# A change to a kernel

A Trainium2 kernel in raw Bass. Each change is traced through the code before it is run; then its result is given, and at the end why.

## The inputs

From the reference program:

~~~python
D_MODEL = 2048
BATCH = 1
SEQ = 256
DEPTH = 1
DEC_BATCH = 8
DEC_SEQ = 4
PAST_LEN = 2048
PAGE_SIZE = 128
MIX_WIDTH = D_MODEL
A_WIDTH = MIX_WIDTH // 2
A_GROUPS = 8
A_GROUP_DIM = A_WIDTH // A_GROUPS
A_CHUNK = 128
B_HEADS = 8
B_KEY_DIM = (MIX_WIDTH - A_WIDTH) // B_HEADS
B_VAL_DIM = B_KEY_DIM
B_WIDTH = B_HEADS * B_VAL_DIM
CONV_W = 4
CONV_DIM = 2 * B_HEADS * B_KEY_DIM + B_WIDTH
DN_CHUNK = 64
IN_DIM = 2 * A_WIDTH + CONV_DIM + B_WIDTH + 2 * B_HEADS
N_GROUPS = 4
EXPERTS_PER_GROUP = 8
N_EXPERTS = N_GROUPS * EXPERTS_PER_GROUP
TOP_K = 2
D_EXPERT = D_MODEL // 4
MOE_BLOCK = 128
PLE_DIM = 256
EPS = 1e-6
kernel_name = "hymba_chunkmlp_gdn_hmoe_ple_step"
~~~

The reference program's inputs, by name, type and shape:

~~~text
x_prompt: float32 [1, 256, 2048]
x_sample: float32 [8, 4, 2048]
state_conv: float32 [1, 8, 3, 3072]
state_delta: float32 [1, 8, 8, 128, 128]
p_prompt: float32 [1, 1, 256, 256]
p_sample: float32 [1, 8, 4, 256]
g_mix: float32 [1, 2048]
w_in: float32 [1, 2048, 6160]
w_s: float32 [1, 8, 128, 128]
b_s: float32 [1, 8, 128]
g_v: float32 [1, 8, 128]
conv_w: float32 [1, 4, 3072]
a_log: float32 [1, 8]
dt_bias: float32 [1, 8]
g_out: float32 [1, 128]
w_out: float32 [1, 2048, 2048]
g_ffn: float32 [1, 2048]
w_group: float32 [1, 2048, 4]
b_group: float32 [1, 4]
w_router: float32 [1, 2048, 32]
b_router: float32 [1, 32]
w_gate: float32 [1, 32, 2048, 512]
w_up: float32 [1, 32, 2048, 512]
w_down: float32 [1, 32, 512, 2048]
g_ple: float32 [1, 2048]
w_ple_gate: float32 [1, 2048, 2048]
w_ple: float32 [1, 256, 2048]
g_final: float32 [2048]
~~~

## The kernel

This version passes the check below. Parts that the changes do not touch are left out, as marked.

~~~python
from contextlib import ExitStack
import numpy as np
import concourse.bass as bass
from concourse import mybir
F32 = mybir.dt.float32
I32 = mybir.dt.int32
ALU = mybir.AluOpType
ACT = mybir.ActivationFunctionType
AX = mybir.AxisListType.X
P = 128
D_MODEL = 2048
KT = D_MODEL // P
PROMPT = 256
SEQS, SEQ_LEN = 8, 4
SAMPLE = SEQS * SEQ_LEN
TOK = PROMPT + SAMPLE
TILES = ((0, 128), (128, 128), (256, SAMPLE))
HEADS = 8
WIDTH = 1024
# ... lines 20 to 23 left out
RAW = PAD + PROMPT + SEQS * SROW
S_AT = PAD + PROMPT
LEVELS = 7
EXPERTS, GROUPS, PER_GROUP = 32, 4, 8
D_EXP = 512
CAP = 64
PAIRS = EXPERTS // 2
MAX_ROUNDS = -(-TOK // CAP)
PLE = 256
EPS = 1e-6
SLOTS, SLOT = 12, 2048
PIECES = 6
Q, K, V, VA, U, Z = range(PIECES)
MOE_SLOT = 16 % SLOTS
RING_BASE = [(HEADS if s < PIECES else 0) + (2 if s < MOE_SLOT else 1) for s in range(SLOTS)]
TAIL_SLOTS = SLOTS - 2
# ... lines 40 to 45 stand in the diff
    row, col = a[:, None], a[None, :]
    same = (row // SEQ_LEN) == (col // SEQ_LEN)
    parts = [("ident", row == col), ("triu", row <= col), ("before", row < col), ("ones", row >= 0 * col),
             ("causal", row >= col), ("strict", row > col),
             ("low0", (row % 2 == 1) & (col == row - 1))]
    for lev in range(LEVELS):
        b = 1 << lev
        parts.append((f"mt{lev}", (col // b % 2 == 1) & (row // b == col // b - 1)))
    parts += [("iota", np.broadcast_to(np.arange(CAP)[None, :], (P, CAP))),
              ("iota99", np.broadcast_to(99 + np.arange(EXPERTS)[None, :], (P, EXPERTS))),
# ... lines 56 to 62 stand in the diff
        at += m.shape[1]
    return np.concatenate([m.astype(np.float32) for _, m in parts], axis=1)
N_CONST = _constants().shape[1]
AHEAD = 4
FILL = [15, 9, 12, 9] + [3, 2] * 5 + [2, 2] + [4, 4, 4, 4, 3]
# ... lines 68 to 71 left out
def tail_slot(c):
    return (MOE_SLOT + c % TAIL_SLOTS) % SLOTS
# ... lines 74 to 81 left out
def trunk(nc, d, o):
    ctx = ExitStack()
    with ctx:
        def sb(name, shape, dt=F32):
            return ctx.enter_context(nc.sbuf_tensor(name, shape, dt))
        def sem(name):
            return ctx.enter_context(nc.semaphore(name))
        def sems(*names):
            return {n: sem(n) for n in names}
# ... lines 91 to 93 left out
        hn = hb[:, :].rearrange("p (t d) -> p t d", t=3)
# ... lines 95 to 97 left out
        ps = ctx.enter_context(nc.psum_tensor("ps", [P, 8, 512], F32))
        def C(name, rows=P, cols=None):
            at, n = CONSTS[name]
            return cst[0:rows, at:at + (cols or n)]
        def slot(s):
            return ring[:, s * SLOT:(s + 1) * SLOT]
# ... lines 104 to 117 left out
        gT = sb("gT", [P, 3, KT])
        gJ = sb("gJ", [P, KT])
# ... lines 120 to 135 left out
        pre = sb("pre", [P, 8, 3, 8])
        ab = sb("ab", [P, 3, 16])
        more = sb("more", [P, 1152])
# ... lines 139 to 206 left out
        lnm, lns, lnr, lnq = (sb(n, [P, 3]) for n in ("lnm", "lns", "lnr", "lnq"))
        zero = sb("zero", [P, 1])
        eps = sb("eps", [P, 1])
        flat = mixT[:, :, :].rearrange("p k n -> p (k n)")
        wd = Carve((flat[:, D_MODEL:], KT * TOK - D_MODEL))
        lgT = more[0:GROUPS + EXPERTS, 3 * PLE:3 * PLE + TOK]
        lg = wd(3, GROUPS + EXPERTS)
        rt = wd(9, 3, EXPERTS)
        rc = wd(12, 3)
        asg = sb("asg", [P, 3, EXPERTS])
        rankm = sb("rankm", [P, 3, EXPERTS + 2])
        wt = sb("wt", [P, 3, EXPERTS + 2])
# ... lines 219 to 224 stand in the diff
        hx = we(2, 4, CAP)
        xT = we(KT, P)
        gu = we(2, D_EXP)
        sg = we(2, 4, CAP)
        Pm = we(3, 2 * CAP)
        WP = we(3, 2 * CAP)
        wpT = sb("wpT", [P, TOK])
        wf = Carve((flat, KT * TOK))
        sig = wf(4, 512)
        pin = more[:, 0:3 * PLE].rearrange("p (t n) -> p t n", t=3)
# ... lines 235 to 241 left out
        ring_in = [sem(f"ring_in{s}") for s in range(SLOTS)]
        ld = sems("ld_const", "ld_x0", "ld_x1", "ld_x2", "ld_small", "ld_route", "ld_conv")
        vec_chain, act_chain = sem("vec_chain"), sem("act_chain")
        outs = sem("outs")
        norm = sems("ss_zero", "rstd", "hnorm", "tile_T", "tile_out_v", "tile_out_a")
        dec = sems("prep_mm", "prep_v", "prep_a")
        E = sems("st_ld", "w_ld", "s0_ld", "st_T", "st_in", "vaT_T", "conv_r", "cs_r", "cs_T",
                 "cs_cp", "cs_st", "va_st", "s2_st", "sn_st", "qkv_r", "sq_r", "ss_mm", "qk_r", "tok_mm", "dd_r", "D_r",
                 "tok_cp", "A_r", "AT_mm", "QKT_r", "NT_r", "W_r", "dS_mm", "W_T", "WT_r", "Wrep", "WTs_r", "ln_d",
                 "ln_sq", "vn_r", "mixA_mm", "mixA_r", "uw_mm", "uw_cp", "WQ_r", "S1_mm", "S1_r", "SQ_mm", "wS_mm",
                 "vn1_r", "vnT_r", "vnTT", "Vm_r", "vns_r", "o_mm", "S2_r", "Sn_r", "os_p", "os_r", "osq_r", "oss_mm", "rn_r", "or_r",
                 "mixB_r")
        lev_mm, lev_cp, lev_x, lev_new = sem("lev_mm"), sem("lev_cp"), sem("lev_x"), sem("lev_new")
# ... lines 255 to 263 stand in the diff
        conv_in = d["state_conv"].rearrange("l b r n -> (l b r) n")
        s_in = d["state_delta"].rearrange("l b h k v -> (l h) k b v")
        w_out = d["w_out"].rearrange("l (k p) n -> p (l k) n", p=P)
        w_pg = d["w_ple_gate"].rearrange("l (k p) n -> p (l k) n", p=P)
# ... lines 268 to 279 left out
        block = ctx.enter_context(nc.Block())
        @block.sync
        def _(sp):
# ... lines 283 to 287 left out
            def load_piece(s, col):
                sp.dma_start(slot(s).rearrange("p (k n) -> p k n", k=KT),
                             w_in[:, :, bass.ds(col, P)]).then_inc(ring_in[s], 16)
            def load_state(cols):
                for s in range(3):
                    sp.dma_start(stt[0:SEQS * PAD, s, :], conv_in[:, bass.ds(cols[s], P)]).then_inc(E["st_ld"], 16)
# ... lines 294 to 300 left out
            def load_delta(h):
                sp.dma_start(Sold, s_in[bass.ds(h, 1)].rearrange("a k b v -> (a k) b v")).then_inc(E["s0_ld"], 16)
            for s in range(PIECES):
                load_piece(s, piece_col[s])
            sp.wait_ge(norm["tile_T"], KT)
# ... lines 306 to 311 left out
            def head(h, pieces, inputs):
                snap = (lambda v: v) if isinstance(h, int) else sp.snap
                c = [snap(h * P + s * WIDTH) for s in range(3)]
                c1 = [snap(h * P + (P + s * WIDTH)) for s in range(3)]
                h1 = snap(h + 1)
                def piece(i):
                    if i < pieces:
                        n, s = divmod(AHEAD + i, PIECES)
                        at = snap(h * PIECES + (AHEAD + i + 1))
                        col = snap(h * P + ((1 + n) * P + piece_col[s]))
# ... lines 322 to 326 left out
                sp.wait_ge(norm["tile_T"], KT)
                sp.wait_ge(E["cs_cp"], h1)
                for s in range(3):
                    sp.dma_start(cv_p[:, bass.ds(c[s], P)], csT[0:PAD, s, :]).then_inc(E["cs_st"], 16)
                    sp.dma_start(cv_s[:, bass.ds(c[s], P)], csT[PAD:PAD + SEQS * PAD, s, :]).then_inc(E["cs_st"], 16)
# ... lines 332 to 334 left out
                sp.dma_start(va_s[:, bass.ds(c[0], P)], vn[0:SAMPLE, 2, :]).then_inc(E["va_st"], 16)
# ... lines 336 to 341 left out
                sp.dma_start(sd_p[bass.ds(h, 1)].rearrange("a k v -> (a k) v"), S2).then_inc(E["s2_st"], 16)
                piece(4)
                sp.wait_ge(E["Sn_r"], h1)
                sp.dma_start(sd_s[bass.ds(h, 1)].rearrange("a k b v -> (a k) b v"), Snew).then_inc(E["sn_st"], 16)
# ... lines 346 to 352 left out
            for c in range(16):
# ... lines 354 to 363 left out
                else:
                    sp.wait_ge(G["out_used"], c - SLOTS + 1)
                sp.dma_start(slot(s).rearrange("p (k n) -> p k n", k=2),
                             w_out[:, 2 * kk:2 * kk + 2, half * 1024:(half + 1) * 1024]).then_inc(ring_in[s], 16)
            def expert_of(c):
                return c // 8 if c < 16 else (c - 16) % 2
            def expert_chunk(c, e):
                r = c % 8 if c < 16 else (c - 16) // 2
                if c < 16:
                    src = (w_gate, w_up)[r % 2][bass.ds(e, 1), r // 2]
                else:
                    src = w_down[bass.ds(e, 1), r]
                s = (MOE_SLOT + c) % SLOTS
                sp.dma_start(slot(s), src.rearrange("a p n -> (a p) n")).then_inc(ring_in[s], 16)
            def gate_chunk(c):
                half, kk = divmod(c, 8)
                sp.dma_start(slot(tail_slot(c)).rearrange("p (k n) -> p k n", k=2),
                             w_pg[:, 2 * kk:2 * kk + 2, half * 1024:(half + 1) * 1024]).then_inc(ring_in[tail_slot(c)], 16)
# ... lines 382 to 387 stand in the diff
                with sp.Fori(0, PAIRS - 1) as it:
                    for c in range(24):
                        e = sp.snap(it * 2 + ((0 if c < 12 else 2) + expert_of((c + 12) % 24)))
                        first_down = 16 - 12
                        if c != first_down + 1:
                            k = sp.snap(r * (24 * PAIRS) + it * 24 + (c + (2 if c == first_down else 1)))
                            sp.wait_ge(M["used"], k)
                        expert_chunk((c + 12) % 24, e)
                for c in range(SLOTS):
                    k = sp.snap(r * (24 * PAIRS) + (24 * (PAIRS - 1) + c + 1))
                    sp.wait_ge(M["used"], k)
                    expert_chunk(c + 12, EXPERTS - 2 + expert_of(c + 12))
                k = [sp.snap(r * (24 * PAIRS) + (24 * (PAIRS - 1) + 12 + c + 1)) for c in range(SLOTS)]
                with sp.If(sp.snap(r + 1) < rounds):
                    for c in range(SLOTS):
                        sp.wait_ge(M["used"], k[c])
                        expert_chunk(c, expert_of(c))
                with sp.Else():
                    for c in range(TAIL_SLOTS):
                        sp.wait_ge(M["used"], k[c])
                        gate_chunk(c)
                    sp.wait_ge(M["used"], k[SLOTS - 1])
# ... lines 410 to 414 left out
            sp.dma_start(gfin[:, :], d["g_final"].rearrange("(a n) -> a n", a=1).to_broadcast([P, D_MODEL])).then_inc(F["gf_in"], 16)
            sp.wait_ge(F["y_r"], 1)
            sp.dma_start(y_p[:, 0, :], y[0]).then_inc(outs, 16)
            sp.wait_ge(F["y1_r"], 1)
            sp.dma_start(y_p[:, 1, :], y[1]).then_inc(outs, 16)
# ... lines 420 to 425 stand in the diff
                return pe.matmul(out, lhsT, rhs, start=start, stop=stop)
            def tr(out, in_, n):
                return pe.transpose(out, in_, C("ident", n, n))
            def tile_transposes(ph, src, ks, banks):
                for k in ks:
                    if k >= len(banks):
                        at = k - len(banks)
                        pe.wait_ge(norm["tile_out_a" if at % 2 else "tile_out_v"], 8 * ph + at // 2 + 1)
                    for t, (off, n) in enumerate(TILES):
                        last = tr(ps[:, banks[k % len(banks)], off:off + n], src[0:n, t, k * P:(k + 1) * P], n)
                    last.then_inc(norm["tile_T"], 1)
            def transposed(ph):
                pe.wait_ge(norm["tile_out_v"], 8 * (ph + 1))
                pe.wait_ge(norm["tile_out_a"], 8 * (ph + 1))
            pe.wait_ge(ld["ld_const"], 16)
            pe.wait_ge(ld["ld_conv"], 16 * 4)
            tr(ps[:, 7, 0:96], cwr[:, :], 96)
            tr(ps[:, 7, 96:96 + 3 * KT], grow[:, :], 3 * KT).then_inc(dec["prep_mm"], 1)
            pe.wait_ge(dec["prep_v"], 1)
            pe.wait_ge(norm["hnorm"], 3)
            tile_transposes(0, hn, range(KT), range(8))
            transposed(0)
            class Projection:
                def __init__(self, pieces):
                    self.at, self.pieces = 0, pieces
                def go(self, n):
                    for _ in range(min(n, KT * len(self.pieces) - self.at)):
                        i, k = divmod(self.at, KT)
                        self.at += 1
                        s, landed, emptied = self.pieces[i]
                        if k == 0:
                            pe.wait_ge(ring_in[s], landed)
# ... lines 458 to 477 left out
            def head(h, fill):
# ... lines 479 to 517 left out
                mm(ps[:, 2, PROMPT:TOK], gcol[0:SAMPLE, 2, :], C("btriu", SAMPLE)).then_inc(E["tok_mm"], 1)
# ... lines 519 to 569 left out
                mm(ps[:, 6, PROMPT:TOK], kbg[0:SAMPLE, 2, :], XTs[0:SAMPLE, :]).then_inc(E["uw_mm"], 1)
# ... lines 571 to 584 left out
                pe.transpose(ps[0:SAMPLE, 5, 0:P], vnTs, C("ident")).then_inc(E["vnTT"], 1)
# ... lines 586 to 591 left out
                mm(ps[:, 4, PROMPT:TOK], vns[0:SAMPLE, :], QKTs[0:SAMPLE, :]).then_inc(E["o_mm"], 1)
# ... lines 593 to 608 left out
            def dense(src, in_sem, in_value, used, slot_of, half, between=None):
                for kk in range(8):
# ... lines 611 to 627 left out
                    last.then_inc(used, 1)
                    if between:
                        between(kk)
            def routed(k):
                if k == 0:
                    pe.wait_ge(G["smp_add"], 1)
# ... lines 634 to 637 left out
                if k:
                    pe.wait_ge(norm["tile_out_v" if k % 2 else "tile_out_a"], 8 + (k - 1) // 2 + 1)
                    return mm(ps[0:GROUPS + EXPERTS, 7, 0:TOK], wr[:, k - 1, :], hT[:, k - 1, :], k == 1, k == KT)
            for half in range(2):
                if half:
                    pe.wait_ge(G["out_add"], 1)
                    pe.wait_ge(G["smp_cp"], 1)
# ... lines 645 to 647 left out
            pe.wait_ge(G["out_add"], 2)
            pe.wait_ge(G["smp_add"], 2)
            for k in range(KT // 2, KT + 1):
                last = routed(k)
            last.then_inc(R["lgT_mm"], 1)
            pe.wait_ge(R["lgT_r"], 1)
            for t, (off, n) in enumerate(TILES):
                last = tr(ps[0:n, 0, t * 36:(t + 1) * 36], lgT[:, off:off + n], GROUPS + EXPERTS)
            last.then_inc(R["route_mm"], 1)
            pe.wait_ge(R["asg_r"], 1)
# ... lines 658 to 660 left out
            mm(ps[:, 1, 32:64], C("before"), a1, False, True)
            mm(ps[0:SAMPLE, 1, 64:96], C("ones", P, SAMPLE), a0, True, False)
            mm(ps[0:SAMPLE, 1, 64:96], C("ones", P, SAMPLE), a1, False, False)
            mm(ps[0:SAMPLE, 1, 64:96], C("before", SAMPLE, SAMPLE), a2, False, True)
# ... lines 665 to 764 stand in the diff
            pe.wait_ge(F["p_in"], 32)
            for t, (off, n) in enumerate(TILES):
                for k in range(2):
                    last = tr(ps[:, 5 + k, off:off + n], pin[0:n, t, k * P:(k + 1) * P], n)
            last.then_inc(F["pT_T"], 1)
            def embedding(half, kk):
# ... lines 771 to 776 left out
                c0 = half * 1024 + n * 512
                for t, (off, m) in enumerate(TILES):
# ... lines 779 to 792 left out
        def _(act):
            def f(out, in_, func=ACT.Copy, **kw):
                return act.activation(out, in_, func, **kw)
# ... lines 796 to 816 left out
            def tiles_out(ph, k0=0, k1=KT, banks=range(8)):
                for k in range(k0 + 1, k1, 2):
                    act.wait_ge(norm["tile_T"], KT * ph + k + 1)
                    f(hT[:, k, :], ps[:, banks[k % len(banks)], 0:TOK], scale=gT[:, ph, k:k + 1]).then_inc(norm["tile_out_a"], 1)
            act.wait_ge(norm["ss_zero"], 1)
# ... lines 822 to 834 left out
            def piece_out(s, this, before):
                bank = ps[:, s % 2, :]
# ... lines 837 to 971 left out
            for half in range(2):
                act.wait_ge(G["out_used"], 8 * (half + 1))
                if half:
                    act.wait_ge(G["smp_add"], 1)
                sample_copies(G["smp_cp"])
                if not half:
                    act.wait_ge(G["out_add"], 1)
                    act.wait_ge(G["smp_add"], 1)
# ... lines 980 to 985 left out
            act.wait_ge(G["out_add"], 2)
            act.wait_ge(G["smp_add"], 2)
            act.wait_ge(G["smp_cp"], 2)
# ... lines 989 to 993 left out
            act.wait_ge(R["lgT_mm"], 1)
            f(lgT, ps[0:GROUPS + EXPERTS, 7, 0:TOK]).then_inc(R["lgT_r"], 1)
            ac.wait()
            for t in range(3):
                last = f(rs2[:, t:t + 1], ss[:, t:t + 1], ACT.Ln, scale=1.0 / D_MODEL, bias=ln_b[:, t:t + 1])
            ac(last)
            ac.wait()
            f(rs2[:, :], rs2[:, :], ACT.Exp, scale=-0.5).then_inc(norm["rstd"], 1)
            act.wait_ge(norm["rstd"], 2)
            for t, (_, n) in enumerate(TILES):
                f(hn[0:n, t, :], x[0:n, t, :], scale=rs2[0:n, t:t + 1]).then_inc(norm["hnorm"], 1)
            act.wait_ge(R["route_in"], 1)
            f(rt[:, 1, :, 0:4], rt[:, 0, :, 0:4], ACT.Exp).then_inc(R["route_exp"], 1)
            act.wait_ge(R["route_in"], 2)
# ... lines 1008 to 1045 stand in the diff
            for k in range(2):
                last = f(pT[:, k, :], ps[:, 5 + k, 0:TOK])
            last.then_inc(F["pT_r"], 1)
            rms()
            act.wait_ge(norm["rstd"], 3)
            def gates(t):
                f(sig[:, 2 * t:2 * t + 2, :], ps[:, 2 * t:2 * t + 2, :], ACT.Sigmoid, scale=rs2[:, t:t + 1]).then_inc(F["sg_r"], 1)
            for half in range(2):
# ... lines 1054 to 1060 left out
                f(smp[0:SAMPLE, 0:2, :], smp[0:SAMPLE, 0:2, :], ACT.Sigmoid, scale=rs2[0:SAMPLE, 2:3]).then_inc(F["ssg_r"], 1)
            rms(lambda t: squares[t], lambda t: act.wait_ge(F["x_new"], 3 + t + 1))
            act.wait_ge(norm["rstd"], 4)
            act.wait_ge(F["xg_r"], 2)
            f(y[1], y[1], scale=rs2[:, 1:2]).then_inc(F["y1_r"], 1)
        @block.vector
        def _(v):
            ch = Chain(v, vec_chain)
            ts, tt, st, cp = v.tensor_scalar, v.tensor_tensor, v.scalar_tensor_tensor, v.tensor_copy
# ... lines 1070 to 1073 left out
            def normalised_rows():
                for t, (_, n) in enumerate(TILES):
                    ts(hn[0:n, t, :], x[0:n, t, :], rs2[0:n, t:t + 1], None, ALU.mult).then_inc(norm["hnorm"], 1)
            def tiles_out(ph, k0=0, k1=KT, banks=range(8)):
                for k in range(k0, k1, 2):
                    v.wait_ge(norm["tile_T"], KT * ph + k + 1)
                    ts(hT[:, k, :], ps[:, banks[k % len(banks)], 0:TOK], gT[:, ph, k:k + 1], None, ALU.mult).then_inc(norm["tile_out_v"], 1)
            v.memset(eps[:, :], EPS)
            v.memset(lnr[:, :], 1.0)
            v.memset(ss_a[:, :], 1.0)
            v.memset(ss[:, :], 1.0).then_inc(norm["ss_zero"], 1)
            v.memset(lnm[:, :], 0.0)
# ... lines 1086 to 1093 stand in the diff
            cp(gT[:, :, :], ps[:, 7, 96:144].rearrange("p (a k) -> p a k", a=3)).then_inc(dec["prep_v"], 1)
            v.wait_ge(dec["prep_v"], 1)
            for t in range(3):
                v.wait_ge(ld[f"ld_x{t}"], 16)
            v.wait_ge(norm["rstd"], 1)
# ... lines 1099 to 1102 left out
            cp(ab[:, 0:2, :], ps[:, 2, 0:32].rearrange("p (t c) -> p t c", t=2))
            ch(cp(ab[0:SAMPLE, 2, :], ps[0:SAMPLE, 2, 32:48]))
            ch.wait()
            for t in range(3):
                last = tt(pre[:, 1, t, :], ab[:, t, 0:HEADS], dtb[:, :], ALU.add)
            ch(last)
            ch.wait()
            st(out=pre[:, 2], in0=pre[:, 1], scalar=-1.0, in1=pre[:, 1], op0=ALU.mult, op1=ALU.max).then_inc(dec["prep_v"], 1)
# ... lines 1111 to 1129 left out
            tt(pre[0:SAMPLE, 7, 2], pre[0:SAMPLE, 6, 2], pre[0:SAMPLE, 5, 2], ALU.subtract).then_inc(dec["prep_v"], 1)
# ... lines 1131 to 1138 left out
            def head(h, loop):
# ... lines 1140 to 1155 left out
                cp(cs[:, :, PAD:].rearrange("p s (b c) -> p s b c", c=PAD), raw_s[:, :, :, SEQ_LEN:]).then_inc(E["cs_r"], 1)
# ... lines 1157 to 1294 left out
            for half in range(2):
                c0 = half * 1024
                v.wait_ge(G["out_used"], 8 * (half + 1))
                for t in range(2):
                    for n in range(2):
                        xs = x[:, t, c0 + n * 512:c0 + (n + 1) * 512]
                        last = tt(xs, xs, ps[:, 2 * t + n, :], ALU.add)
                last.then_inc(G["out_add"], 1)
                v.wait_ge(G["smp_cp"], half + 1)
                xs = x[0:SAMPLE, 2, c0:c0 + 1024].rearrange("p (n c) -> p n c", n=2)
                ch(tt(xs, xs, smp[0:SAMPLE, 0:2, :], ALU.add))
                ch.wait()
                tt(xs, xs, smp[0:SAMPLE, 2:4, :], ALU.add).then_inc(G["smp_add"], 1)
                if not half:
                    tiles_out(1, 0, KT // 2, D_BANKS)
            v.wait_ge(G["out_add"], 2)
            v.wait_ge(G["smp_add"], 2)
# ... lines 1312 to 1317 left out
            v.wait_ge(norm["rstd"], 2)
            v.wait_ge(R["route_mm"], 1)
# ... lines 1320 to 1338 left out
            tt(rt[:, 0, :, 0:4], gl, c3(rc[:, 0, :], GROUPS), ALU.subtract).then_inc(R["route_in"], 1)
# ... lines 1340 to 1354 left out
            tt(rc[:, 4, :], rc[:, 6, :], rc[:, 3, :], ALU.subtract).then_inc(R["route_in"], 1)
            tt(asg[:, :, :], rt[:, 7], rt[:, 8], ALU.add).then_inc(R["asg_r"], 1)
            v.wait_ge(R["route_exp"], 1)
            seq(lambda: v.tensor_reduce(rc[:, 7, :], rt[:, 1, :, 0:4], AX, ALU.add),
                lambda: v.reciprocal(rc[:, 2, :], rc[:, 7, :]))
            v.wait_ge(R["route_exp"], 2)
# ... lines 1361 to 1367 left out
            v.wait_ge(R["asg_r"], 1)
            v.wait_ge(R["route_mm"], 2)
# ... lines 1370 to 1375 left out
            for q in range(1, MAX_ROUNDS):
                last = ts(rnd[:, q:q + 1], cnt[:, :], float(CAP * q), None, ALU.is_gt)
# ... lines 1378 to 1380 left out
            seq(lambda: v.tensor_reduce(cnt[:, :], rnd[:, :], AX, ALU.add))
            cp(rnd_i[:, :], cnt[:, :]).then_inc(R["rounds_r"], 1)
            v.wait_ge(R["rounds_r"], 1)
            rounds = v.value_load(rnd_i[0:1, 0:1], min_val=1, max_val=MAX_ROUNDS)
            def one_hots(e0):
                for t, (_, n) in enumerate(TILES):
                    for ex in range(2):
                        last = ts(Pm[0:n, t, ex * CAP:(ex + 1) * CAP], C("iota", n), rankm[0:n, t, bass.ds(e0 + ex, 1)],
                                  None, ALU.is_equal)
                last.then_inc(M["P_r"], 1)
            def weighted(e0):
                for t, (_, n) in enumerate(TILES):
                    for ex in range(2):
# ... lines 1394 to 1453 stand in the diff
            for half in range(2):
                c0 = half * 1024
                for n in range(2):
                    for t, (_, m) in enumerate(TILES):
                        v.wait_ge(F["pp_mm"], half * 6 + n * 3 + t + 1)
                        cp(tmp[0:m, t, n * 512:(n + 1) * 512], ps[0:m, 5 + t, :]).then_inc(F["pp_r"], 1)
                v.wait_ge(F["pp_r"], 6 * (half + 1))
                for t, (_, m) in enumerate(TILES):
                    if t == 1:
                        v.wait_ge(F["sigs_r"], half + 1)
                        tt(smp[0:SAMPLE, 0:2, :], smp[0:SAMPLE, 0:2, :], smp[0:SAMPLE, 2:4, :], ALU.add).then_inc(F["ssum"], 1)
                    if t < 2:
                        v.wait_ge(F["sg_r"], 2 * half + t + 1)
                        gate = sig[:, 2 * t:2 * t + 2, :]
                    else:
                        v.wait_ge(F["ssg_r"], half + 1)
                        gate = smp[0:SAMPLE, 0:2, :]
# ... lines 1471 to 1473 left out
                    xs = x[0:m, t, c0:c0 + 1024]
                    tt(xs, xs, tmp[0:m, t, :], ALU.add).then_inc(F["x_new"], 1)
# ... lines 1476 to 1480 left out
            v.wait_ge(norm["rstd"], 4)
            for t in (0, 2):
                n = TILES[t][1]
                ts(y[t][0:n, :], y[t][0:n, :], rs2[0:n, t:t + 1], None, ALU.mult).then_inc(F["y_r"], 1)
# ... lines 1485 to 1504 left out
~~~

## The check

Each version is built for the chip and then run in the instruction-level simulator with its race detector on. The run must end, and the outputs must be finite and agree with the reference within bounds. A version can fail by a data race, a semaphore race, a deadlock, NaN or inf, wrong values, a read of memory that it has not written, or a refusal by the build. The simulator fills memory that was never written with NaN and refuses most reads of bytes that still belong to an earlier tile.

## Change 1, to the kernel above

~~~diff
--- before.py
+++ after.py
@@ -40,6 +40,7 @@
 V_CHAIN, A_CHAIN = 19, 4
 D_BANKS = (5, 6)
 FAR = 1e6
+NO_ROW = 4096.0
 CONSTS = {}
 def _constants():
     a = np.arange(P)
@@ -56,7 +57,9 @@
               ("rep", row == a[None, :SAMPLE] % SEQ_LEN),
               ("seq", row // SEQ_LEN == np.arange(SEQS)[None, :]),
               ("btriu", (same & (row <= col))[:, :SAMPLE]), ("ball", same[:, :SAMPLE]),
-              ("bcausal", (same & (row >= col))[:, :SAMPLE]), ("bstrict", (same & (row > col))[:, :SAMPLE])]
+              ("bcausal", (same & (row >= col))[:, :SAMPLE]), ("bstrict", (same & (row > col))[:, :SAMPLE]),
+              ("token", row + P * np.arange(3)[None, :] - NO_ROW),
+              ("last_row", np.where(row == P - 1, TOK - 1.0, NO_ROW))]
     at = 0
     for name, m in parts:
         CONSTS[name] = (at, m.shape[1])
@@ -219,6 +222,9 @@
         cnt = sb("cnt", [P, 1])
         rnd = sb("rnd", [P, MAX_ROUNDS])
         rnd_i = sb("rnd_i", [P, 1], I32)
+        gate = sb("gate", [1, 2])
+        slot_row = sb("slot_row", [P, 1], I32)
+        h2_rows = nc.dram_tensor("h2_rows", (TOK, D_MODEL), F32).ap()
         we = Carve((flat, KT * TOK), (hT[:, :, :].rearrange("p k n -> p (k n)"), KT * TOK))
         xg = we(D_MODEL)
         yx = we(D_MODEL)
@@ -255,9 +261,8 @@
         piece_mm, piece_ev = sem("piece_mm"), sem("piece_ev")
         G = sems("out_used", "out_add", "smp_cp", "smp_add")
         R = sems("lgT_mm", "lgT_r", "route_mm", "route_in", "route_exp", "asg_r", "rounds_r")
-        M = sems("P_r", "WP_r", "wpt_T", "wpt_cp", "s0", "s1", "gT0", "gT1", "silu0", "silu1", "h0", "h1",
-                 "gathA", "gathB", "rank_r", "xgA_v", "xgB_v", "xgA_a", "xgB_a", "y_v", "y_a", "xT_T", "xT_r",
-                 "c0", "c1", "c2", "add0", "add1", "add2", "used", "moe_v")
+        M = sems("h2_st", "P_r", "WP_r", "idx_mm", "idx_r", "gath", "wpt_T", "wpt_cp", "s0", "s1", "gT0", "gT1", "silu0", "silu1",
+                 "h0", "h1", "xT_T", "xT_v", "xT_a", "y_mm", "y_v", "y_a", "c", "add", "used", "rank_r", "xg_zero", "moe_v")
         F = sems("p_in", "pT_T", "pT_r", "gate_used", "sigs_r", "ssum", "sg_r", "ssg_r", "pp_mm", "pp_r", "x_new", "xg_r",
                  "y_r", "y1_r", "gf_in", "wp_in")
         w_in = d["w_in"].rearrange("l (k p) n -> p (l k) n", p=P)
@@ -382,6 +387,9 @@
             for c in range(SLOTS):
                 sp.wait_ge(G["out_used"], c + 16 - SLOTS + 1)
                 expert_chunk(c, expert_of(c))
+            for t, (off, n) in enumerate(TILES):
+                sp.wait_ge(norm["hnorm"], 3 + t + 1)
+                sp.dma_start(h2_rows[off:off + n, :], hn[0:n, t, :]).then_inc(M["h2_st"], 16)
             sp.wait_ge(R["rounds_r"], 1)
             rounds = sp.value_load(rnd_i[0:1, 0:1], min_val=1, max_val=MAX_ROUNDS)
             with sp.Fori(0, rounds) as r:
@@ -420,6 +428,31 @@
             sp.wait_ge(F["y_r"], 2)
             sp.dma_start(y_s, y[2][0:SAMPLE, :]).then_inc(outs, 16)
             sp.wait_ge(outs, 48)
+        @block.gpsimd
+        def _(pool):
+            pool.wait_ge(G["out_used"], 16)
+            pool.memset(gate[:, :], 0.0)
+            pool.memset(xg, 0.0).then_inc(M["xg_zero"], 1)
+            pool.wait_ge(M["xg_zero"], 1)
+            pool.wait_ge(M["h2_st"], 16 * 3)
+            pool.wait_ge(R["rounds_r"], 1)
+            rounds = pool.value_load(rnd_i[0:1, 0:1], min_val=1, max_val=MAX_ROUNDS)
+            def gather():
+                pool.indirect_dma_start(xg, None, h2_rows, bass.IndirectOffsetOnAxis(ap=slot_row[:, 0:1], axis=0),
+                                        bounds_check=TOK - 1, oob_is_err=False).then_inc(M["gath"], 16)
+            with pool.Fori(0, rounds) as r:
+                first = pool.snap(r * PAIRS + 1)
+                pool.wait_ge(M["idx_r"], first)
+                pool.tensor_tensor(gate[:, :], gate[:, :], gate[:, :], ALU.add)
+                gather()
+                with pool.Fori(0, PAIRS - 1) as it:
+                    n1 = pool.snap(r * PAIRS + it + 1)
+                    n2 = pool.snap(n1 + 1)
+                    transposed = pool.snap(n1 * 4)
+                    pool.wait_ge(M["xT_T"], transposed)
+                    pool.wait_ge(M["idx_r"], n2)
+                    pool.tensor_tensor(gate[:, :], gate[:, :], gate[:, :], ALU.add)
+                    gather()
         @block.tensor
         def _(pe):
             def mm(out, lhsT, rhs, start=True, stop=True):
@@ -665,100 +698,102 @@
             mm(ps[:, 1, 96:128], C("ones"), a0, True, False)
             mm(ps[:, 1, 96:128], C("ones"), a1, False, False)
             mm(ps[:, 1, 96:128], C("ones", SAMPLE), a2, False, True).then_inc(R["route_mm"], 1)
-            pe.wait_ge(norm["hnorm"], 6)
             pe.wait_ge(R["rounds_r"], 1)
             rounds = pe.value_load(rnd_i[0:1, 0:1], min_val=1, max_val=MAX_ROUNDS)
-            def gather(nn, banks):
-                for n in nn:
-                    for t, (off, m) in enumerate(TILES):
-                        last = mm(ps[:, banks[n], :], Pm[0:m, t, :], hn[0:m, t, n * 512:(n + 1) * 512], t == 0, t == 2)
-                return last
-            def expert_inputs(v_a, v_v):
-                pe.wait_ge(M["xgB_v"], v_v)
-                pe.wait_ge(M["xgB_a"], v_a)
-                for j in range(4):
+            def slot_rows():
+                for t, (_, m) in enumerate(TILES):
+                    last = mm(ps[:, 6, 0:1], Pm[0:m, t, :], C("token", m)[:, t:t + 1], t == 0, t == 2)
+                last.then_inc(M["idx_mm"], 1)
+            def expert_inputs(js):
+                for j in js:
                     xv = xg[:, j * 512:(j + 1) * 512].rearrange("s (q i) -> s i q", i=4)
                     for i in range(4):
-                        last = tr(ps[:, 4 + j, i * P:(i + 1) * P], xv[:, i, :], P)
-                last.then_inc(M["xT_T"], 1)
-            BANK = (0, 1, 6, 7)
+                        last = tr(ps[:, j, i * P:(i + 1) * P], xv[:, i, :], P)
+                    last.then_inc(M["xT_T"], 1)
+            def gate_transposes(ex, bank):
+                for i in range(4):
+                    last = tr(ps[:, bank, i * P:(i + 1) * P], gu[:, ex, :].rearrange("s (q i) -> s i q", i=4)[:, i, :], P)
+                last.then_inc(M[f"gT{ex}"], 1)
+            def pair(r, it, more):
+                snap = pe.snap
+                n0 = snap(r * PAIRS + it)
+                n1, n2 = snap(n0 + 1), snap(n0 + 2)
+                in1, in2 = snap((n0 * 2 + 1) * 16), snap((n0 * 2 + 2) * 16)
+                moe_v = {(b, q): snap((in1, in2)[q] + b) for b in sorted({16 * v for v in RING_BASE}) for q in range(2)}
+                def landed(c):
+                    s = (MOE_SLOT + c) % SLOTS
+                    return ring_in[s], moe_v[16 * RING_BASE[s], c // SLOTS]
+                def gate_up(ex, j):
+                    for u in range(2):
+                        pe.wait_ge(*landed(8 * ex + 2 * j + u))
+                    for i in range(4):
+                        k = 4 * j + i
+                        for u in range(2):
+                            s = (MOE_SLOT + 8 * ex + 2 * j + u) % SLOTS
+                            last = mm(ps[64 * u:64 * u + 64, 4 + ex, :], xT[:, k, ex * CAP:(ex + 1) * CAP],
+                                      slot(s)[:, i * 512:(i + 1) * 512], k == 0, k == KT - 1)
+                            if i == 3:
+                                last.then_inc(M["used"], 1)
+                for j in range(4):
+                    pe.wait_ge(M["xT_a" if j % 2 else "xT_v"], snap(n0 * 2 + (j // 2 + 1)))
+                    gate_up(0, j)
+                    if j == 2:
+                        pe.wait_ge(M["add"], snap(n0 * 9 + 1))
+                        if more:
+                            pe.wait_ge(M["P_r"], n2)
+                            slot_rows()
+                        pe.wait_ge(M["WP_r"], n1)
+                        for t, (off, m) in enumerate(TILES):
+                            last = pe.transpose(ps[:, 7, off:off + m], WP[0:m, t, :], C("ident", m, m))
+                        last.then_inc(M["wpt_T"], 1)
+                for j in range(4):
+                    gate_up(1, j)
+                    if j == 0:
+                        pe.wait_ge(M["s0"], n1)
+                        if more:
+                            pe.wait_ge(M["idx_r"], n2)
+                        gate_transposes(0, 6)
+                if more:
+                    pe.wait_ge(M["gath"], snap(n2 * 16))
+                    expert_inputs((0, 1))
+                pe.wait_ge(M["s1"], n1)
+                pe.wait_ge(M["wpt_cp"], n1)
+                gate_transposes(1, 7)
+                if more:
+                    expert_inputs((2, 3))
+                pe.wait_ge(M["h0"], n1)
+                pe.wait_ge(M["h1"], n1)
+                for i in range(4):
+                    for ex in range(2):
+                        pe.wait_ge(*landed(16 + 2 * i + ex))
+                    for n in range(4):
+                        if more and i == 0:
+                            pe.wait_ge(M["xT_a" if n % 2 else "xT_v"], snap(n1 * 2 + (n // 2 + 1)))
+                        for ex in range(2):
+                            s = (MOE_SLOT + 16 + 2 * i + ex) % SLOTS
+                            last = mm(ps[64 * ex:64 * ex + 64, n, :], hx[:, ex, i, :], slot(s)[:, n * 512:(n + 1) * 512],
+                                      i == 0, i == 3)
+                            if n == 3:
+                                last.then_inc(M["used"], 1)
+                        if i == 3 and n < 3:
+                            last.then_inc(M["y_mm"], 1)
+                for n in range(4):
+                    pe.wait_ge(M["y_v" if n % 2 else "y_a"], snap(n0 * 2 + (n // 2 + 1)))
+                    for t, (off, m) in enumerate(TILES[:2]):
+                        mm(ps[:, ((4, 5), (6, 7), (0, 1), (2, 3))[n][t], :], wpT[:, off:off + m],
+                           yx[:, n * 512:(n + 1) * 512]).then_inc(M["c"], 1)
+                pe.wait_ge(M["add"], snap(n0 * 9 + 3))
+                for n in range(4):
+                    last = mm(ps[32 * n:32 * n + 32, 5, :], wpT[:, PROMPT:TOK], yx[:, n * 512:(n + 1) * 512])
+                last.then_inc(M["c"], 1)
             with pe.Fori(0, rounds) as r:
-                q1 = pe.snap(r * (PAIRS + 1) + 1)
-                n0 = pe.snap(r * PAIRS)
-                pe.wait_ge(M["add2"], pe.snap(n0 + 1))
-                pe.wait_ge(M["P_r"], q1)
-                gather((0, 1), BANK).then_inc(M["gathA"], 1)
-                gather((2, 3), BANK).then_inc(M["gathB"], 1)
-                expert_inputs(q1, q1)
-                with pe.Fori(0, PAIRS) as it:
-                    n0 = pe.snap(r * PAIRS + it)
-                    n1 = pe.snap(n0 + 1)
-                    q1 = pe.snap(r * (PAIRS + 1) + it + 1)
-                    q2 = pe.snap(q1 + 1)
-                    in1 = pe.snap((n0 * 2 + 1) * 16)
-                    in2 = pe.snap((n0 * 2 + 2) * 16)
-                    def landed(c):
-                        s = (MOE_SLOT + c) % SLOTS
-                        b = RING_BASE[s] * 16
-                        return ring_in[s], (moe_v[b, c // SLOTS])
-                    moe_v = {(b, q): pe.snap((in1, in2)[q] + b) for b in sorted({16 * v for v in RING_BASE}) for q in range(2)}
-                    pe.wait_ge(M["WP_r"], q1)
-                    pe.wait_ge(M["add2"], n1)
-                    for t, (off, m) in enumerate(TILES):
-                        last = pe.transpose(ps[:, 2, off:off + m], WP[0:m, t, :], C("ident", m, m))
-                    last.then_inc(M["wpt_T"], 1)
-                    pe.wait_ge(M["xT_r"], q1)
-                    for ex in range(2):
-                        for j in range(4):
-                            for u in range(2):
-                                sm, v = landed(8 * ex + 2 * j + u)
-                                pe.wait_ge(sm, v)
-                            for i in range(4):
-                                k = 4 * j + i
-                                for u in range(2):
-                                    s = (MOE_SLOT + 8 * ex + 2 * j + u) % SLOTS
-                                    last = mm(ps[64 * u:64 * u + 64, 4 + ex, :], xT[:, k, ex * CAP:(ex + 1) * CAP],
-                                              slot(s)[:, i * 512:(i + 1) * 512], k == 0, k == KT - 1)
-                                    if i == 3:
-                                        last.then_inc(M["used"], 1)
-                    pe.wait_ge(M["s0"], n1)
-                    pe.wait_ge(M["wpt_cp"], n1)
-                    for i in range(4):
-                        last = tr(ps[:, 2, i * P:(i + 1) * P], gu[:, 0, :].rearrange("s (q i) -> s i q", i=4)[:, i, :], P)
-                    last.then_inc(M["gT0"], 1)
-                    pe.wait_ge(M["P_r"], q2)
-                    gather((0, 1), BANK).then_inc(M["gathA"], 1)
-                    pe.wait_ge(M["s1"], n1)
-                    for i in range(4):
-                        last = tr(ps[:, 3, i * P:(i + 1) * P], gu[:, 1, :].rearrange("s (q i) -> s i q", i=4)[:, i, :], P)
-                    last.then_inc(M["gT1"], 1)
-                    gather((2, 3), BANK).then_inc(M["gathB"], 1)
-                    pe.wait_ge(M["xgA_v"], q2)
-                    pe.wait_ge(M["xgA_a"], q2)
-                    pe.wait_ge(M["h0"], n1)
-                    pe.wait_ge(M["h1"], n1)
-                    for i in range(4):
-                        for ex in range(2):
-                            sm, v = landed(16 + 2 * i + ex)
-                            pe.wait_ge(sm, v)
-                        for n in range(4):
-                            for ex in range(2):
-                                s = (MOE_SLOT + 16 + 2 * i + ex) % SLOTS
-                                last = mm(ps[64 * ex:64 * ex + 64, n, :], hx[:, ex, i, :], slot(s)[:, n * 512:(n + 1) * 512],
-                                          i == 0, i == 3)
-                                if n == 3:
-                                    last.then_inc(M["used"], 1)
-                    expert_inputs(q2, q2)
-                    pe.wait_ge(M["y_v"], n1)
-                    pe.wait_ge(M["y_a"], n1)
-                    for t, (off, m) in enumerate(TILES):
-                        if t == 1:
-                            pe.wait_ge(M["xT_r"], q2)
-                        if t == 2:
-                            pe.wait_ge(M["add0"], n1)
-                        for n in range(4):
-                            last = mm(ps[0:m, (t % 2) * 4 + n, :], wpT[:, off:off + m], yx[:, n * 512:(n + 1) * 512])
-                        last.then_inc(M[f"c{t}"], 1)
+                pe.wait_ge(M["P_r"], pe.snap(r * PAIRS + 1))
+                slot_rows()
+                pe.wait_ge(M["gath"], pe.snap((r * PAIRS + 1) * 16))
+                expert_inputs(range(4))
+                with pe.Fori(0, PAIRS - 1) as it:
+                    pair(r, it, True)
+                pair(r, PAIRS - 1, False)
             pe.wait_ge(M["moe_v"], 1)
             tile_transposes(2, x, range(KT), range(8))
             transposed(2)
@@ -1008,38 +1043,42 @@
             f(rc[:, 5, :], rc[:, 4, :], ACT.Exp).then_inc(R["route_exp"], 1)
             act.wait_ge(R["rounds_r"], 1)
             rounds = act.value_load(rnd_i[0:1, 0:1], min_val=1, max_val=MAX_ROUNDS)
-            def rows_out(j, bank):
-                return f(xg[:, j * 512:(j + 1) * 512], ps[:, bank, :])
+            def input_out(j, value):
+                act.wait_ge(M["xT_T"], value)
+                for i in range(4):
+                    k = 4 * j + i
+                    last = f(xT[:, k, :], ps[:, j, i * P:(i + 1) * P], scale=gJ[:, k:k + 1])
+                last.then_inc(M["xT_a"], 1)
+            def pair(r, it, more):
+                snap = act.snap
+                n0 = snap(r * PAIRS + it)
+                n1, n2 = snap(n0 + 1), snap(n0 + 2)
+                act.wait_ge(M["wpt_T"], n2)
+                f(wpT[:, :], ps[:, 7, 0:TOK]).then_inc(M["wpt_cp"], 1)
+                act.wait_ge(M["used"], snap(n0 * 24 + 8))
+                f(gu[:, 0, :], ps[:, 4, :]).then_inc(M["s0"], 1)
+                act.wait_ge(M["gT0"], n1)
+                f(sg[:, 0], ps[:, 6, :].rearrange("p (i s) -> p i s", i=4)[:, :, 0:CAP], ACT.Silu).then_inc(M["silu0"], 1)
+                act.wait_ge(M["used"], snap(n0 * 24 + 16))
+                f(gu[:, 1, :], ps[:, 5, :]).then_inc(M["s1"], 1)
+                if more:
+                    input_out(1, snap(n1 * 4 + 2))
+                act.wait_ge(M["gT1"], n1)
+                f(sg[:, 1], ps[:, 7, :].rearrange("p (i s) -> p i s", i=4)[:, :, 0:CAP], ACT.Silu).then_inc(M["silu1"], 1)
+                if more:
+                    input_out(3, snap(n1 * 4 + 4))
+                act.wait_ge(M["y_mm"], snap(n0 * 3 + 1))
+                f(yx[:, 0:512], ps[:, 0, :]).then_inc(M["y_a"], 1)
+                act.wait_ge(M["y_mm"], snap(n0 * 3 + 3))
+                f(yx[:, 1024:1536], ps[:, 2, :]).then_inc(M["y_a"], 1)
+            act.preload_act_table_set("silu_and_others")
             with act.Fori(0, rounds) as r:
-                q1 = act.snap(r * (PAIRS + 1) + 1)
-                act.wait_ge(M["gathA"], q1)
-                rows_out(1, 1).then_inc(M["xgA_a"], 1)
-                act.wait_ge(M["gathB"], q1)
-                rows_out(3, 7).then_inc(M["xgB_a"], 1)
-                with act.Fori(0, PAIRS) as it:
-                    n1 = act.snap(r * PAIRS + it + 1)
-                    q2 = act.snap(r * (PAIRS + 1) + it + 2)
-                    u0 = act.snap((r * PAIRS + it) * 24 + 8)
-                    u1 = act.snap(u0 + 8)
-                    u2 = act.snap(u0 + 16)
-                    act.wait_ge(M["wpt_T"], n1)
-                    f(wpT[:, :], ps[:, 2, 0:TOK]).then_inc(M["wpt_cp"], 1)
-                    act.wait_ge(M["used"], u0)
-                    f(gu[:, 0, :], ps[:, 4, :]).then_inc(M["s0"], 1)
-                    act.wait_ge(M["gT0"], n1)
-                    f(sg[:, 0], ps[:, 2, :].rearrange("p (i s) -> p i s", i=4)[:, :, 0:CAP], ACT.Silu).then_inc(M["silu0"], 1)
-                    act.wait_ge(M["used"], u1)
-                    f(gu[:, 1, :], ps[:, 5, :]).then_inc(M["s1"], 1)
-                    act.wait_ge(M["gathA"], q2)
-                    rows_out(1, 1).then_inc(M["xgA_a"], 1)
-                    act.wait_ge(M["gT1"], n1)
-                    f(sg[:, 1], ps[:, 3, :].rearrange("p (i s) -> p i s", i=4)[:, :, 0:CAP], ACT.Silu).then_inc(M["silu1"], 1)
-                    act.wait_ge(M["gathB"], q2)
-                    rows_out(3, 7).then_inc(M["xgB_a"], 1)
-                    act.wait_ge(M["used"], u2)
-                    f(yx[:, 512:1024], ps[:, 1, :])
-                    f(yx[:, 1536:2048], ps[:, 3, :]).then_inc(M["y_a"], 1)
-                    act.wait_ge(M["h1"], n1)
+                first = act.snap(r * PAIRS)
+                input_out(1, act.snap(first * 4 + 2))
+                input_out(3, act.snap(first * 4 + 4))
+                with act.Fori(0, PAIRS - 1) as it:
+                    pair(r, it, True)
+                pair(r, PAIRS - 1, False)
             act.wait_ge(M["moe_v"], 1)
             tiles_out(2)
             act.wait_ge(F["pT_T"], 1)
@@ -1086,8 +1125,8 @@
             v.memset(ab[:, :, :], 0.0)
             v.memset(zero[:, :], 0.0).then_inc(E["s2_st"], 1)
             v.memset(lns[:, :], 0.0).then_inc(E["sn_st"], 1)
-            v.memset(lnq[:, :], 0.0).then_inc(M["add2"], 1)
-            v.memset(pre[:, :, :, :], 0.0)
+            v.memset(lnq[:, :], 0.0).then_inc(M["add"], 1)
+            v.memset(pre[:, :, :, :], 0.0).then_inc(M["wpt_T"], 1)
             ch(v.memset(raw[:, :, 0:PAD], 0.0))
             v.wait_ge(dec["prep_mm"], 1)
             cp(cw[:, :, :, :], ps[:, 7, 0:96].rearrange("p (w s h) -> p w s h", w=TAPS, s=3))
@@ -1394,60 +1433,65 @@
                         last = ts(WP[0:n, t, ex * CAP:(ex + 1) * CAP], C("iota", n), rankm[0:n, t, bass.ds(e0 + ex, 1)],
                                   wt[0:n, t, bass.ds(e0 + ex, 1)], ALU.is_equal, ALU.mult)
                 last.then_inc(M["WP_r"], 1)
-            def rows_out(j, bank):
-                return cp(xg[:, j * 512:(j + 1) * 512], ps[:, bank, :])
-            def xT_out():
-                for j in range(4):
-                    for i in range(4):
-                        k = 4 * j + i
-                        last = ts(xT[:, k, :], ps[:, 4 + j, i * P:(i + 1) * P], gJ[:, k:k + 1], None, ALU.mult)
-                last.then_inc(M["xT_r"], 1)
+            def slot_rows_out():
+                ts(slot_row[:, :], ps[:, 6, 0:1], NO_ROW, C("last_row"), ALU.add, ALU.min).then_inc(M["idx_r"], 1)
+            def input_out(j, value):
+                v.wait_ge(M["xT_T"], value)
+                for i in range(4):
+                    k = 4 * j + i
+                    last = ts(xT[:, k, :], ps[:, j, i * P:(i + 1) * P], gJ[:, k:k + 1], None, ALU.mult)
+                last.then_inc(M["xT_v"], 1)
+            def pair(r, it, more):
+                snap = v.snap
+                n0 = snap(r * PAIRS + it)
+                n1, n2 = snap(n0 + 1), snap(n0 + 2)
+                up = lambda bank: ps[:, bank, :].rearrange("p (i s) -> p i s", i=4)[:, :, CAP:]
+                v.wait_ge(M["wpt_T"], n1)
+                weighted(snap(it * 2))
+                if more:
+                    one_hots(snap(it * 2 + 2))
+                    v.wait_ge(M["idx_mm"], n2)
+                    v.wait_ge(M["gath"], snap(n1 * 16))
+                    slot_rows_out()
+                v.wait_ge(M["silu0"], n1)
+                tt(hx[:, 0], sg[:, 0], up(6), ALU.mult).then_inc(M["h0"], 1)
+                if more:
+                    input_out(0, snap(n1 * 4 + 1))
+                v.wait_ge(M["silu1"], n1)
+                tt(hx[:, 1], sg[:, 1], up(7), ALU.mult).then_inc(M["h1"], 1)
+                if more:
+                    input_out(2, snap(n1 * 4 + 3))
+                v.wait_ge(M["y_mm"], snap(n0 * 3 + 2))
+                cp(yx[:, 512:1024], ps[:, 1, :]).then_inc(M["y_v"], 1)
+                v.wait_ge(M["used"], snap(n0 * 24 + 24))
+                cp(yx[:, 1536:2048], ps[:, 3, :]).then_inc(M["y_v"], 1)
+                v.wait_ge(M["add"], snap(n0 * 9 + 1))
+                for n in range(4):
+                    for t in range(2):
+                        v.wait_ge(M["c"], snap(n0 * 9 + (2 * n + t + 1)))
+                        xs = x[:, t, n * 512:(n + 1) * 512]
+                        tt(xs, xs, ps[:, ((4, 5), (6, 7), (0, 1), (2, 3))[n][t], :], ALU.add).then_inc(M["add"], 1)
+                v.wait_ge(M["c"], snap(n0 * 9 + 9))
+                for n in range(4):
+                    xs = x[0:SAMPLE, 2, n * 512:(n + 1) * 512]
+                    last = tt(xs, xs, ps[32 * n:32 * n + 32, 5, :], ALU.add)
+                last.then_inc(M["add"], 1)
             with v.Fori(0, rounds) as r:
-                q1 = v.snap(r * (PAIRS + 1) + 1)
-                n0 = v.snap(r * PAIRS)
+                first = v.snap(r * PAIRS)
                 one_hots(0)
-                weighted(0)
-                v.wait_ge(M["gathA"], q1)
-                rows_out(0, 0).then_inc(M["xgA_v"], 1)
-                v.wait_ge(M["gathB"], q1)
-                rows_out(2, 6).then_inc(M["xgB_v"], 1)
-                v.wait_ge(M["xT_T"], q1)
-                xT_out()
-                with v.Fori(0, PAIRS) as it:
-                    n1 = v.snap(r * PAIRS + it + 1)
-                    q2 = v.snap(r * (PAIRS + 1) + it + 2)
-                    u2 = v.snap((r * PAIRS + it) * 24 + 24)
-                    e2 = v.snap(it * 2 + 2)
-                    one_hots(e2)
-                    v.wait_ge(M["wpt_T"], n1)
-                    weighted(e2)
-                    v.wait_ge(M["silu0"], n1)
-                    tt(hx[:, 0], sg[:, 0], ps[:, 2, :].rearrange("p (i s) -> p i s", i=4)[:, :, CAP:], ALU.mult).then_inc(M["h0"], 1)
-                    v.wait_ge(M["gathA"], q2)
-                    rows_out(0, 0).then_inc(M["xgA_v"], 1)
-                    v.wait_ge(M["silu1"], n1)
-                    tt(hx[:, 1], sg[:, 1], ps[:, 3, :].rearrange("p (i s) -> p i s", i=4)[:, :, CAP:], ALU.mult).then_inc(M["h1"], 1)
-                    v.wait_ge(M["gathB"], q2)
-                    rows_out(2, 6).then_inc(M["xgB_v"], 1)
-                    v.wait_ge(M["used"], u2)
-                    cp(yx[:, 0:512], ps[:, 0, :])
-                    cp(yx[:, 1024:1536], ps[:, 2, :]).then_inc(M["y_v"], 1)
-                    v.wait_ge(M["xT_T"], q2)
-                    xT_out()
-                    v.wait_ge(M["add2"], n1)
-                    for t, (_, n) in enumerate(TILES):
-                        v.wait_ge(M[f"c{t}"], n1)
-                        for c in range(2):
-                            xs = x[0:n, t, c * 1024:(c + 1) * 1024].rearrange("p (a b) -> p a b", a=2)
-                            b0 = (t % 2) * 4 + 2 * c
-                            last = tt(xs, xs, ps[0:n, b0:b0 + 2, :], ALU.add)
-                        last.then_inc(M[f"add{t}"], 1)
-                e_end = v.snap((r + 1) * (PAIRS + 1))
+                v.wait_ge(M["idx_mm"], v.snap(first + 1))
+                slot_rows_out()
+                input_out(0, v.snap(first * 4 + 1))
+                input_out(2, v.snap(first * 4 + 3))
+                with v.Fori(0, PAIRS - 1) as it:
+                    pair(r, it, True)
+                pair(r, PAIRS - 1, False)
+                e_end = v.snap((r + 1) * PAIRS)
                 v.wait_ge(M["P_r"], e_end)
                 v.wait_ge(M["WP_r"], e_end)
                 ts(rankm[:, :, :], rankm[:, :, :], -float(CAP), None, ALU.add).then_inc(M["rank_r"], 1)
                 v.wait_ge(M["rank_r"], v.snap(r + 1))
-                v.wait_ge(M["add2"], v.snap((r + 1) * PAIRS + 1))
+                v.wait_ge(M["add"], v.snap((r + 1) * PAIRS * 9 + 1))
             v.memset(zero[:, :], 0.0).then_inc(M["moe_v"], 1)
             tiles_out(2)
             v.wait_ge(norm["rstd"], 3)
~~~

### Trace

1. Hunks in diff order.
 - Constants: `NO_ROW`, tables `token` (3 columns) and `last_row` (1 column).
 - Buffers: `gate` [1,2], `slot_row` [P,1] int32, DRAM `h2_rows`.
 - Semaphores: the `M` list is rewritten.
 - Sync: three stores of `hn` into `h2_rows`.
 - Gpsimd: zeroes `xg`, then one indirect gather per pair.
 - Tensor: `slot_rows` (bank 6), `expert_inputs` (banks 0-3), a new `pair` over banks 0-7.
 - Scalar and Vector: matching `pair` bodies. Two startup memsets now seed `add` and `wpt_T` with 1.

2. Index arithmetic. `token` holds row + 128t - 4096, and `Pm` selects at most one token per slot, so bank 6 column 0 holds token - 4096, or 0 for an empty slot. `slot_rows_out` adds 4096 and takes the minimum with `last_row`. A filled slot gives its token 0..287. An empty slot in rows 0-126 gives 4096, which is above `bounds_check=TOK - 1` and is skipped. Row 127, if empty, gives 287. The values are small integers, exact in fp32. The operands are legal: PSUM input, an immediate, a [P,1] scalar, and an int32 output in SBUF.

3. Do skipped rows expose unwritten bytes? `pool.memset(xg, 0.0).then_inc(M["xg_zero"], 1)` and its wait precede the first gather; later skipped rows hold finite older rows. `WP` is zero for such slots, since its `is_equal` fails. Row 127's default read of row 287 is weighted zero as well. Closed.

4. `h2_rows`: hnorm is 3 after the first phase, and Scalar adds 1 per tile. Sync waits 4, 5, 6 and stores n rows, together 288. Pool waits `16 * 3`, the full count of all three, which satisfies the Trainium skill's rule that only the full count means landed. The removed PE `hnorm` wait of 6 also ordered Scalar's read of `x` before later adds; the chain hnorm, h2_st, gath, PE, `c`, Vector replaces it.

5. The `xg` memset follows `out_used` 16, so the dense matmuls have read `mixT`. `wd` starts at column D_MODEL, so the router scratch is clear of `xg`. Whether an omitted line uses those first 2048 columns is not shown.

6. Gather hazards. In the loop, Pool waits `xT_T >= n1 * 4`. With n0 = 0 that is 4: all four transpose groups of pair 0 have read `xg`. The wait `idx_r >= n2` is 2. In the loop's `pair`, Vector rewrites `slot_row` only after `gath >= n1 * 16`, so the previous gather has read it. At a new round, idx_r follows PE's slot_rows, hence all earlier transposes. The dummy `gate` operation rewrites its own bytes in partition 0: the Trainium skill warns of Pool instructions that read another core's partitions, and here one core owns all of it. The operands are SBUF. Closed.

7. Counts over a round:
 - P_r, WP_r, idx_mm, idx_r and gath: 16 steps each (1 + 15, or 16 pairs for WP_r).
 - xT_T: 4 + 15·4 = 64; the next round's `first * 4` is 64.
 - xT_v and xT_a: 2 + 30 = 32.
 - y_mm 48; y_v and y_a 32; c 16·9; add 16·9 above its seed.
 - used: 8 + 8 + 8 = 24 per pair, as sync's formula needs.

 For pair 7 of round 0, PE waits xT at 15 and 16, add at 64 and gath at 144. For pair 15, `more` is False and no input is prefetched; round 1 begins with its own.

8. Banks 4 and 5. Could pair n+1's first `gate_up(0, 0)` overwrite bank 4 while Vector is still adding? The previous pair ended with `pe.wait_ge(M["add"], snap(n0 * 9 + 3))`: seed plus two adds, which are exactly banks 4 and 5. The sample product then goes to bank 5, and `gate_up(1, ...)` comes after the wait for `n0 * 9 + 1` at j == 2, where n0 is the new pair. Closed.

9. Banks 6 and 7. `slot_rows` and the `WP` transposes follow that full add wait. `gate_transposes(0, 6)` waits idx_r n2, so Vector has read the row numbers. `gate_transposes(1, 7)` waits wpt_cp. The combine into (6, 7) follows h0 and h1, waited by PE. For a new round, bank 6 is guarded by P_r, issued after Vector's end-of-round add wait.

10. Banks 0-3. Input transposes come after the add wait. Each y bank n waits the matching xT_a or xT_v of pair n1. Combine n = 2 writes banks 0 and 1 after the first y_a and y_v; n = 3 writes banks 2 and 3 after the second ones. Scalar reads bank 0 at y_mm 1 and bank 2 at 3, Vector bank 1 at 2 and bank 3 at used 24. All match the order of i == 3.

11. The sample products go to `ps[32n:32n+32, 5]`, four quadrants, each with its own clear of written bits, so none erases another. Vector adds each into partitions 0-31 of `x`. One input is SBUF and one PSUM; the Trainium skill's quadrant hang and refusal concern two SBUF inputs. Closed on that rule.

12. SBUF reuse. `xT` is rewritten after transposes that follow both gate_up calls on PE, where matmuls complete in order. `wpT` is rewritten after wpt_T of the new pair, past the old combines. `yx` is rewritten after y_mm, same reason. `sg` and `gu` follow gT0 and gT1, and PE has waited the earlier h0 and h1; so the removed Scalar wait on h1 is covered. `Pm` is rewritten after idx_mm; `WP` after wpt_T n1. `hx` follows the previous `used` wait.

13. Is there a cycle? Vector: weighted, one_hots, then idx_mm n2. PE reaches slot_rows at j == 2, needing only the inputs, chunks, earlier adds and P_r n2, already posted. Then idx_r frees PE's gate transposes and Pool's gather; PE waits gath only after gate_up(1). Sync's stores sit before its rounds loop and depend on Scalar's hnorm alone. No cycle.

14. Builder questions. In the final call `it` is the integer 15, so `weighted(snap(it * 2))` passes plain 30 to `v.snap`, whereas sync's `head` avoids snap for an integer. What snap does with an integer is not shown, nor the register budget for the many PE snaps. No failure follows from printed lines. The semaphore list shrinks from 31 to 28, and SBUF growth is a few words per partition.

15. Forecast. No fault was found in the order, counts or values. The riskiest new access is the gather overwriting `xg`, closed by `pool.wait_ge(M["xT_T"], transposed)`; next is the reuse of bank 4, closed by the add wait of `n0 * 9 + 3`. The residual doubt is the integer snap. A pass is expected.

Verdict before the run: it passes the check (chance of passing: 74 in 100).

### Result

The version failed with a data race.

~~~text
RaceCondition: Single-core race (core 0)
READ(gate) without proper synchronization with prior op WRITE(gate) which is Pool instruction #8, but this READ is only synchronized with Pool instructions through #6.
Prior Instruction I-710 :  PL TensorTensor wait:S[idx_r]>=R[Pool_tmp_707] out=[dt.float32@gate_set:[[2, 1], [1, 2]]] in=[dt.float32@gate_set:[[2, 1], [1, 2]], dt.float32@gate_set:[[2, 1], [1, 2]]] op=AluOpType.add 
Current Instruction I-729 :  PL TensorTensor wait:S[idx_r]>=R[Pool_tmp_726] out=[dt.float32@gate_set:[[2, 1], [1, 2]]] in=[dt.float32@gate_set:[[2, 1], [1, 2]], dt.float32@gate_set:[[2, 1], [1, 2]]] op=AluOpType.add 
~~~

## Trying a fix

The message has Pool `TensorTensor` I-729 reading `gate` while synchronized only through Pool instruction #6; I-710, Pool instruction #8, wrote `gate`. By their waits, I-710 is the operation behind `pool.wait_ge(M["idx_r"], first)` and I-729 the one behind `n2`. Both read and write `gate`, and neither increments a semaphore. The waits on `xT_T` and `idx_r` report PE and Vector work, and `gath` reports the DMA, so none proves that the earlier addition finished. The added gate lines set the fault off: one core owning partition 0, step 6's ground for closing it, supplies no completion. A repair must signal each addition and wait for it before the next, also across rounds. A counter waited just before each gather does this and keeps the gate.

~~~diff
--- before.py
+++ after.py
@@ -262,5 +262,5 @@
         G = sems("out_used", "out_add", "smp_cp", "smp_add")
         R = sems("lgT_mm", "lgT_r", "route_mm", "route_in", "route_exp", "asg_r", "rounds_r")
-        M = sems("h2_st", "P_r", "WP_r", "idx_mm", "idx_r", "gath", "wpt_T", "wpt_cp", "s0", "s1", "gT0", "gT1", "silu0", "silu1",
+        M = sems("h2_st", "P_r", "WP_r", "idx_mm", "idx_r", "gate_r", "gath", "wpt_T", "wpt_cp", "s0", "s1", "gT0", "gT1", "silu0", "silu1",
                  "h0", "h1", "xT_T", "xT_v", "xT_a", "y_mm", "y_v", "y_a", "c", "add", "used", "rank_r", "xg_zero", "moe_v")
         F = sems("p_in", "pT_T", "pT_r", "gate_used", "sigs_r", "ssum", "sg_r", "ssg_r", "pp_mm", "pp_r", "x_new", "xg_r",
@@ -444,5 +444,6 @@
                 first = pool.snap(r * PAIRS + 1)
                 pool.wait_ge(M["idx_r"], first)
-                pool.tensor_tensor(gate[:, :], gate[:, :], gate[:, :], ALU.add)
+                pool.tensor_tensor(gate[:, :], gate[:, :], gate[:, :], ALU.add).then_inc(M["gate_r"], 1)
+                pool.wait_ge(M["gate_r"], first)
                 gather()
                 with pool.Fori(0, PAIRS - 1) as it:
@@ -452,5 +453,6 @@
                     pool.wait_ge(M["xT_T"], transposed)
                     pool.wait_ge(M["idx_r"], n2)
-                    pool.tensor_tensor(gate[:, :], gate[:, :], gate[:, :], ALU.add)
+                    pool.tensor_tensor(gate[:, :], gate[:, :], gate[:, :], ALU.add).then_inc(M["gate_r"], 1)
+                    pool.wait_ge(M["gate_r"], n2)
                     gather()
         @block.tensor
~~~

Each round makes 1 + 15 additions, so `first` equals the count at its first addition and `n2` the count at each later one; the next round continues at 17. Each addition is therefore complete before its gather and before the next addition. Pool waits only on its own issued work, so no cycle arises. One semaphore is added to a list that had shrunk by three. The remaining risk is a later race in the new pair schedule that this early stop hid. Chance of passing: 80 in 100.

The patched version passed the check.

The pass confirms the counts and the order for both additions; the patched version was not run on a chip. The patch cures the reported race by semaphore. It gives up any overlap of an addition with its own gather, since a wait just before the next addition would do. "Pool waits only on its own issued work" is false: Pool also waits on `xT_T` and `idx_r`; the new waits are on its own work. "A repair must signal each addition" is too strong as well: with the additions left out, no repeated access to `gate` would remain to race. That version was not run.

## Why change 1 failed

The deciding rule comes from the message: a later Pool instruction needs a synchronisation that covers the earlier Pool write, and Pool queue order is not accepted. Before the change the printed lines had neither this `gate` buffer nor a gpsimd block, so they held no such pair of accesses.

On a chip the result would not change. Once the memset has landed, `gate` is 0 and every add writes 0 + 0, so a stale read returns 0. No printed line reads `gate` for data. Both adds also start at the same partition, so the same Q7 core serves both, and the Trainium skill's page on TensorE calls GPSIMD strict FIFO per Q7. Only the checker objects; no chip run shows it (not run).

The trace in hindsight. Step 6 reached the right line and closed it wrongly: "The dummy `gate` operation rewrites its own bytes in partition 0 ... one core owns all of it. The operands are SBUF. Closed." It took the Trainium skill's warning about reads across different Q7 cores as the only ordering need among Pool instructions, and so assumed that one core's program order satisfies the race detector.

Listing increments would have shown the gap. `pool.memset(xg, 0.0)`, on the line after the `gate` memset, has a `.then_inc` and a matching wait on `xg_zero`; the additions had neither.

Step 15 then ranked the gather and bank 4 as the riskiest accesses and left `gate` out. The integer passed to `snap`, doubted in step 14, stands unchanged in the patched version, so it was no fault. The recounts of step 7 hold: 64, 32, 48 and 144 for `gath` at pair 7.

To carry over. When a change adds a Pool instruction that reads and rewrites one buffer in a loop, find the increment on that instruction, or on a later Pool compute instruction, and the wait that meets it before the next trip, or an explicit Pool drain between the two. The `gate` memset has no increment of its own; the one on the `xg` memset after it, with its wait, was enough for the first addition. A DMA issued after it on the same queue, and posting its own semaphore, did not count as its completion here.
